# A change to a kernel

A Trainium2 kernel in raw Bass. Each change is traced through the code before it is run; then its result is given, and at the end why.

## The inputs

From the reference program:

~~~python
D_MODEL = 1024
BATCH = 1
SEQ = 256
DEPTH = 2
GRID_W = 64
CTX_LEN = 256
HEAD_DIM = 64
Q_BLOCK = 128
ROPE_THETA = 10000.0
EPS = 1e-6
MIX_HALF = D_MODEL // 2
NA_HEADS = MIX_HALF // HEAD_DIM
NA_WIN_R = 8
NA_WIN_C = 16
DA_VDIM = 2 * HEAD_DIM
DA_HEADS = MIX_HALF // DA_VDIM
GQA_Q_HEADS = MIX_HALF // HEAD_DIM
GQA_KV_HEADS = GQA_Q_HEADS // 4
HY_WIDTH = MIX_HALF
HY_EMB_DIM = 33
HY_FILTER_ORDER = 64
HY_FAST_DECAY = 0.3
HY_SLOW_DECAY = 1.5
HY_DECAY_TARGET = 1e-2
FFN_HIDDEN = ((8 * D_MODEL // 3 + 255) // 256) * 256
NA_WIDTH = NA_HEADS * HEAD_DIM
DA_QK_WIDTH = DA_HEADS * 2 * HEAD_DIM
DA_V_WIDTH = DA_HEADS * DA_VDIM
EVEN_IN = 3 * NA_WIDTH + 2 * DA_QK_WIDTH + DA_V_WIDTH
EVEN_MIX = NA_WIDTH + DA_V_WIDTH
GQA_Q_WIDTH = GQA_Q_HEADS * HEAD_DIM
GQA_KV_WIDTH = GQA_KV_HEADS * HEAD_DIM
ODD_IN = GQA_Q_WIDTH + 2 * GQA_KV_WIDTH + 3 * HY_WIDTH
ODD_MIX = GQA_Q_WIDTH + HY_WIDTH
N_EVEN = (DEPTH + 1) // 2
N_ODD = DEPTH // 2
F32 = jnp.float32
NSA_HEADS = 8
def setup_inputs(seed=0):
    out = dict(first_inputs(seed))
    for name, value in second_inputs(seed + 1).items():
        if name != "x":
            out[name + "_2"] = value
    return out
def setup_inputs(seed=0):
    import zlib
    import numpy as np
    out = dict(_drawn_inputs(seed))
    spreads = {}
    factors = {'na_q_gain': 6.885,
     'na_k_gain': 7.295,
     'na_rpb': 8.0,
     'da_q_gain': 4.63,
     'da_k_gain': 4.161,
     'da_lambda_k1': 4.857,
     'da_lambda_q2': 5.088,
     'da_lambda_k2': 8.0,
     'gqa_q_gain': 8.0,
     'gqa_k_gain': 8.0,
     'hy_freq': 6.996,
     'rel_bias_2': 4.897,
     'ev_mix_norm_2': 7.458,
     'nsa_q_norm_2': 8.0,
     'nsa_k_norm_2': 8.0,
     'nsa_cmp_pos_2': 8.0,
     'mla_cq_norm_2': 8.0,
     'mla_ckv_norm_2': 8.0,
     'mla_q_norm_2': 8.0,
     'mla_k_norm_2': 8.0,
     'ev_ffn_norm_2': 3.776,
     'od_ffn_norm_2': 23.208,
     'moe_b_router_2': 58.768,
     'od_mix_norm_2': 4.102}
    for name, (base, spread) in spreads.items():
        noise = np.random.default_rng([zlib.crc32(name.encode()), seed]).standard_normal(out[name].shape)
        drawn = base * np.exp(spread * noise) if base else spread * noise
        out[name] = jnp.asarray(drawn.astype(out[name].dtype))
    for name, factor in factors.items():
        out[name] = (out[name] * factor).astype(out[name].dtype)
    return out
~~~

## The kernel

This version passes the check below. Parts that the changes do not touch are left out, as marked.

~~~python
from contextlib import ExitStack
import math
import numpy as np
import concourse.bass as bass
from concourse import mybir
F32 = mybir.dt.float32
F32R = mybir.dt.float32r
ALU = mybir.AluOpType
ACT = mybir.ActivationFunctionType
AX = mybir.AxisListType
P = 128
D = 1024
KT = D // P
TOK = 256
TT = 2 * TOK
GRID_W = 64
# ... lines 17 to 23 left out
N_CMP, CMP_STRIDE, CMP_BLOCK = 15, 16, 32
BUCKETS = 32
MLA_QK, MLA_NOPE, MLA_ROPE = 96, 64, 32
# ... lines 27 to 47 left out
    ("hb", 3), ("hfreq", 1), ("hw1", 64), ("hw2", 64), ("hw3", 64), ("relb", 8), ("ev_norm", 8),
    ("nsa_q", 1), ("nsa_k", 3), ("pos", 32), ("cw2k", 256), ("cw2v", 128), ("cq_n", 2), ("ckv_n", 1),
    ("mla_q", 1), ("mla_k", 1), ("eff_norm", 8), ("od_norm", 8), ("of_norm", 8), ("convw", 24),
    ("router", 64), ("brouter", 8),
]
# ... lines 53 to 59 stand in the diff
    at, out = 0, {}
    for name, n in table:
        out[name] = (at, at + n)
        at += n
    return out, at
PCOL, NPAR = columns(PARAMS)
CCOL, NCON = columns(CONSTS)
class Signal:
    def __init__(self, sem):
        self.sem, self.base = sem, 0
    def at(self, k):
        return self.sem, self.base + k
    def advance(self, n):
        self.base += n
class Chain:
    def __init__(self, sem):
        self.sem, self.base = sem, 0
    def step(self, eng, ins):
        ins.then_inc(self.sem, 1)
        self.base += 1
        eng.wait_ge(self.sem, self.base)
class Machine:
    def __init__(self, nc, stack, dram):
        self.nc, self.dram = nc, dram
        def sb(name, shape):
            return stack.enter_context(nc.sbuf_tensor(name, shape, F32))
# ... lines 86 to 90 left out
        self.bias = sb("bias", [P, 16 * TOK])
        self.par = sb("par", [P, NPAR])
        self.con = sb("con", [P, NCON])
# ... lines 94 to 97 left out
        self.zeros = self.bias[:, NE * TOK:NE * TOK + 512]
        self.bank = [stack.enter_context(nc.psum_tensor(f"bank{i}", [P, 512], F32)) for i in range(8)]
        self.product_ready = signal("product_ready")
# ... lines 101 to 143 left out
        self.table_stored = signal("table_stored")
        self.rpb_cleared = signal("rpb_cleared")
        self.rpb_loaded = signal("rpb_loaded")
        self.rpb_stored = signal("rpb_stored")
        self.bias_loaded = signal("bias_loaded")
# ... lines 149 to 160 left out
        self.cleared = signal("cleared")
        self.row_ready = signal("row_ready")
        self.row_copied = signal("row_copied")
# ... lines 164 to 168 left out
        self.product_used_by = {"scalar": signal("product_used_by_scalar"), "vector": signal("product_used_by_vector")}
        self.rpb_rows = nc.dram_tensor("rpb_rows", (64, 56, P), F32, kind="Internal")
# ... lines 171 to 173 left out
        self.vstep = Chain(stack.enter_context(nc.semaphore("vector_step")))
# ... lines 175 to 181 left out
    def open_scratch(self):
        def sb(name, width):
            return self.scratch.enter_context(self.nc.sbuf_tensor(f"{name}{self.chunk}", [P, width], F32))
        self.work = sb("work", 24 * TT)
        self.vals = sb("vals", 4 * D)
        self.scr = sb("scr", 12 * TT)
    def close_scratch(self):
        self.scratch.close()
    def p(self, name, i=0, n=None, rows=P):
        a, b = PCOL[name]
        return self.par[0:rows, a + i:(a + i + n) if n else b]
    def c(self, name, i=0, n=None, rows=P):
        a, b = CCOL[name]
        return self.con[0:rows, a + i:(a + i + n) if n else b]
    def slot(self, k):
        return self.ring[:, (self.chunk + k) % RING, :]
# ... lines 198 to 203 left out
    def refill(self, sp, frees):
        for k, (signal, value) in enumerate(frees):
# ... lines 206 to 208 left out
def product_stage(m, items, frees):
    nc = m.nc
    with nc.Block(no_gpsimd_drain=True) as block:
        @block.sync
        def _(sp):
            m.refill(sp, [(m.product_ready, k) for k in frees])
        @block.tensor
        def _(pe):
            for i, (chunks, multiply, _, _) in enumerate(items):
                for k in chunks:
                    m.wait_chunk(pe, k)
                if i >= 6:
                    pe.wait_ge(*m.product_used_by[items[i - 6][2]].at(count(items, i - 6)))
                multiply(pe, m.bank[i % 6]).then_inc(m.product_ready.sem, 1)
        @block.scalar
        def _(act):
            for i, (_, _, engine, take) in enumerate(items):
                if engine == "scalar":
                    act.wait_ge(*m.product_ready.at(i + 1))
                    take(act, m.bank[i % 6]).then_inc(m.product_used_by["scalar"].sem, 1)
        @block.vector
        def _(dve):
            for i, (_, _, engine, take) in enumerate(items):
                if engine == "vector":
                    dve.wait_ge(*m.product_ready.at(i + 1))
                    take(dve, m.bank[i % 6]).then_inc(m.product_used_by["vector"].sem, 1)
    m.product_ready.advance(len(items))
    for engine in ("scalar", "vector"):
        m.product_used_by[engine].advance(sum(it[2] == engine for it in items))
    m.chunk += len(frees)
def count(items, i):
    return sum(it[2] == items[i][2] for it in items[:i + 1])
def norm_stage(m, tokens, gain, shift):
    nc = m.nc
    halves = tokens // TOK
    sq = m.scr[:, 0:2 * TT].rearrange("p (b t) -> p b t", b=2)
    root, rstd = m.scr[:, 2 * TT:2 * TT + tokens], m.scr[:, 3 * TT:3 * TT + tokens]
    with nc.Block(no_gpsimd_drain=True) as block:
        @block.scalar
        def _(act):
# ... lines 249 to 253 left out
            act.activation(root, m.bank[0][:, 0:tokens], ACT.Sqrt, bias=m.c("eps"), scale=1.0 / D)\
               .then_inc(m.norm_root.sem, 1)
            if shift is not None:
                for k in range(KT):
                    for f in range(halves):
                        act.wait_ge(*m.norm_scaled.at(halves * k + f + 1))
                        hk = m.h[:, k, f * TOK:(f + 1) * TOK]
                        act.activation(hk, hk, ACT.Identity, bias=shift(k, f)).then_inc(m.h_ready.sem, 1)
# ... lines 262 to 268 left out
        def _(dve):
            dve.wait_ge(*m.norm_root.at(1))
            m.vstep.step(dve, dve.reciprocal(rstd, root))
# ... lines 272 to 282 left out
def project_stage(m, tiles, frees, ones, inv_width, clear=()):
    nc = m.nc
    n = len(tiles)
    sq = m.scr[:, 0:2 * TT].rearrange("p (b t) -> p b t", b=2)
    root = m.scr[:, 2 * TT:4 * TT].rearrange("p (b t) -> p b t", b=2)
    rstd = m.scr[:, 4 * TT:6 * TT].rearrange("p (b t) -> p b t", b=2)
    side = m.scr[:, 6 * TT:8 * TT].rearrange("p (b t) -> p b t", b=2)
    whole = m.scr[:, 8 * TT:11 * TT].rearrange("p (b t) -> p b t", b=3)
    for i, t in enumerate(tiles):
        t["split"] = isinstance(t["out"], tuple)
        t["normed"] = whole[:, i % 3, 0:t["cols"]] if t["split"] else t["out"]
    turned = [i for i in range(n) if tiles[i]["turn"]]
    nth = {i: k for k, i in enumerate(turned)}
    with nc.Block(no_gpsimd_drain=True) as block:
        @block.sync
        def _(sp):
# ... lines 299 to 308 stand in the diff
                if i < n:
                    for k in tiles[i]["chunks"]:
                        m.wait_chunk(pe, k)
                    if i >= 3:
                        pe.wait_ge(*m.tile_normed.at(i - 2))
                    tiles[i]["multiply"](pe, m.bank[i % 3]).then_inc(m.product_ready.sem, 1)
# ... lines 315 to 320 left out
                              sq[0:t["rows"], b, 0:t["cols"]], start=True, stop=True).then_inc(m.sums_ready.sem, 1)
# ... lines 322 to 330 left out
        def _(act):
            for i in range(n + 1):
                if i < n:
                    t, b = tiles[i], i % 2
                    act.wait_ge(*m.product_ready.at(i + 1))
# ... lines 336 to 339 left out
                if i >= 1:
# ... lines 341 to 344 left out
                    act.activation(root[0:t["rows"], b, 0:t["cols"]], m.bank[3 + b][0:t["rows"], 0:t["cols"]],
                                   ACT.Sqrt, bias=m.c("eps", rows=t["rows"]), scale=inv_width)\
                       .then_inc(m.root_ready.sem, 1)
        @block.vector
        def _(dve):
            for i in range(n + 3):
                if i < n:
# ... lines 352 to 354 left out
                    m.vstep.step(dve, dve.reciprocal(rstd[0:r, b, 0:w], root[0:r, b, 0:w]))
# ... lines 356 to 366 left out
                if 0 <= j < n and tiles[j]["turn"]:
# ... lines 368 to 372 left out
                    wide = lambda ap: ap[0:r, :].unsqueeze(1).to_broadcast([r, g, TOK])
# ... lines 374 to 376 left out
                    m.vstep.step(dve, dve.tensor_tensor(three(x[:, 0:w]), three(x[:, 0:w]), wide(cos), ALU.mult))
                    if not t["split"]:
                        last = dve.tensor_tensor(x[:, 0:w], x[:, 0:w], side[0:r, q % 2, 0:w], ALU.add)
                    else:
                        for o, lo, hi in ((t["out"][0], 0, 64), (t["out"][1], 64, P)):
                            last = dve.tensor_tensor(o[lo:hi, 0:w], x[lo:hi, 0:w], side[lo:hi, q % 2, 0:w], ALU.add)
# ... lines 383 to 385 left out
    m.product_ready.advance(n)
# ... lines 387 to 392 left out
    m.cleared.advance(len(clear))
    m.chunk += len(frees)
def attention_stage(m, units):
    nc = m.nc
    steps = [(u, b) for u, unit in enumerate(units) for b in range(len(unit["branches"]))]
    branch = [units[u]["branches"][b] for u, b in steps]
    maps = [(i, mp) for i, br in enumerate(branch) for mp in br["maps"]]
    of_step = [[s for s, (j, _) in enumerate(maps) if j == i] for i in range(len(steps))]
    n_steps, n_maps = len(steps), len(maps)
    NB, NT, NS = 6, 3, 3
    probs = m.scr[:, 0:NB * TT].rearrange("p (b t) -> p b t", b=NB)
    turned = m.scr[:, NB * TT:(NB + NT) * TT].rearrange("p (b t) -> p b t", b=NT)
    diag = m.scr[:, (NB + NT) * TT:(NB + NT) * TT + NB * P].rearrange("p (b t) -> p b t", b=NB)
# ... lines 406 to 409 left out
    with nc.Block(no_gpsimd_drain=True) as block:
        @block.tensor
        def _(pe):
            for i in range(n_steps + 3):
# ... lines 414 to 420 left out
                if 2 <= i <= n_steps + 1:
# ... lines 422 to 425 left out
                    for k, (lo, size, _) in enumerate(branch[j]["keys"]):
# ... lines 427 to 480 left out
                ins = dve.tensor_tensor_reduce(probs[:, s % NB, 0:w], score_bank(s)[:, 0:w], mp["bias"], -1.0, BIG,
                                               ALU.add, ALU.min, first)
# ... lines 483 to 530 left out
class Split:
    def __init__(self, m, stack, tag, hidden, tokens=TOK):
        def sb(name, shape, kind=F32R):
            return stack.enter_context(m.nc.sbuf_tensor(f"{name}_{tag}", shape, kind))
# ... lines 535 to 550 left out
    def multiply(self, pe, out, u, w0, high, low, start, stop):
        b = u % UNITS
        w = slice(w0 * P, (w0 + 1) * P)
        pe.matmul(out, self.w_high[:, b, w], high, start=start, stop=False)
        pe.matmul(out, self.w_high[:, b, w], low, start=False, stop=False)
        return pe.matmul(out, self.w_low[:, b, w], high, start=False, stop=stop)
def unit_width(u, ups):
    return D if u < ups else FE
def ffn_stage(m, name, seq, layer, gate):
# ... lines 560 to 569 left out
    with nc.Block(no_gpsimd_drain=True) as block:
# ... lines 571 to 648 left out
        def _(dve):
# ... lines 650 to 653 left out
            def outer_taps(j, turns):
# ... lines 655 to 657 left out
                dve.scalar_tensor_tensor(out=c[:, 1:TOK], in0=g[:, 0:TOK - 1], scalar=tap(at, 0), in1=c[:, 1:TOK],
                                         op0=ALU.mult, op1=ALU.add).then_inc(m.conv_half.sem, 1)
# ... lines 660 to 688 left out
            def add(k):
# ... lines 690 to 723 left out
        last = add_residual(dve, m, bank[:, f * TOK:(f + 1) * TOK], k, f * TOK, gate and gate(k, f))
    return last
def split_stage(m, tag, tokens, items, place=()):
# ... lines 727 to 733 left out
    with nc.Block(no_gpsimd_drain=True) as block:
# ... lines 735 to 738 left out
        def _(pe):
            for i, (n, _) in enumerate(items):
                if i >= 6:
                    pe.wait_ge(*m.product_used_by["vector"].at(i - 5))
# ... lines 743 to 764 left out
        def _(dve):
            def take(i):
                dve.wait_ge(*m.unit_done.at(ends[i]))
                items[i][1](dve, m.bank[i % 6], own).then_inc(m.product_used_by["vector"].sem, 1)
# ... lines 769 to 873 left out
        last = pe.matmul(m.bank[b][:, :], m.c("ident"), m.zeros, start=False, stop=True)
# ... lines 875 to 919 left out
class Own:
    def __init__(self, m, stack):
        def sb(name, shape, kind=F32R):
            return stack.enter_context(m.nc.sbuf_tensor(f"own_{name}", shape, kind))
# ... lines 924 to 979 left out
        last = pe.matmul(s.chunk_out(c), m.c("ident"), m.zeros[:, 0:256], start=True, stop=True)
# ... lines 981 to 1033 left out
        last = pe.matmul(m.bank[b][:, :], m.c("ident"), m.zeros, start=False, stop=True)
# ... lines 1035 to 1083 left out
            last = dve.tensor_scalar(s.place[:, t, :], m.c("iota"), column(2, t, e), column(0, t, e),
                                     ALU.is_equal, ALU.mult)
# ... lines 1086 to 1119 left out
                    last = dve.tensor_scalar(s.shared[:, t, :], m.c("iota"), column(2, t, e), column(1, t, e),
                                             ALU.is_equal, ALU.mult)
# ... lines 1122 to 1134 left out
def route_stage(m):
    nc = m.nc
    sc = m.scr
# ... lines 1138 to 1141 left out
    before = sc[:, 1600:1600 + P]
    count = sc[:, 1800:1801]
    top, pick = sc[:, 96:100].rearrange("p (i t) -> p i t", i=2), sc[:, 100:104].rearrange("p (i t) -> p i t", i=2)
    gap, ratio, one, w0, w1 = (sc[:, 104 + 2 * i:106 + 2 * i] for i in range(5))
# ... lines 1146 to 1148 left out
    with nc.Block(no_gpsimd_drain=True) as block:
# ... lines 1150 to 1178 left out
        def _(dve):
            dve.wait_ge(*m.route_pe.at(1))
            m.vstep.step(dve, dve.tensor_tensor(
                logit, m.bank[0][:, 0:16].rearrange("p (t e) -> p t e", t=2),
                m.p("brouter").unsqueeze(1).to_broadcast([P, 2, 8]), ALU.add))
            prio = m.c("prio").unsqueeze(1).to_broadcast([P, 2, 8])
            wide = lambda ap: ap.unsqueeze(2).to_broadcast([P, 2, 8])
            for i, src in enumerate((logit, rest)):
                m.vstep.step(dve, dve.reduce_max(top[:, i, :], src, AX.X))
                m.vstep.step(dve, dve.tensor_tensor(tmp, src, wide(top[:, i, :]), ALU.is_equal))
                m.vstep.step(dve, dve.tensor_tensor(tmp, tmp, prio, ALU.mult))
                m.vstep.step(dve, dve.reduce_max(pick[:, i, :], tmp, AX.X))
                m.vstep.step(dve, dve.tensor_tensor(hit[i], tmp, wide(pick[:, i, :]), ALU.is_equal))
                if i == 0:
                    m.vstep.step(dve, dve.scalar_tensor_tensor(out=rest, in0=hit[0], scalar=NEG, in1=logit,
                                                               op0=ALU.mult, op1=ALU.add))
            dve.tensor_tensor(gap, top[:, 1, :], top[:, 0, :], ALU.subtract).then_inc(m.route_dve.sem, 1)
            m.vstep.step(dve, dve.tensor_copy(select, m.c("ident", 0, 8, rows=8).unsqueeze(2)
                                              .to_broadcast([8, NE, P])))
            m.vstep.step(dve, dve.tensor_scalar(before, m.c("causal", P, P), 0.0, None, ALU.is_lt))
            m.vstep.step(dve, dve.memset(m.routing[:, :], 0.0))
            dve.tensor_tensor(chosen, hit[0], hit[1], ALU.add).then_inc(m.mask_ready.sem, 1)
            dve.wait_ge(*m.tok_norm.at(1))
            m.vstep.step(dve, dve.tensor_scalar(one, ratio, 1.0, None, ALU.add))
            m.vstep.step(dve, dve.reciprocal(w0, one))
            m.vstep.step(dve, dve.tensor_tensor(w1, ratio, w0, ALU.mult))
            m.vstep.step(dve, dve.tensor_tensor(tmp, hit[0], wide(w0), ALU.mult))
            m.vstep.step(dve, dve.tensor_tensor(hit[1], hit[1], wide(w1), ALU.mult))
            dve.tensor_tensor(weight, tmp, hit[1], ALU.add).then_inc(m.route_dve.sem, 1)
            dve.wait_ge(*m.ranks_ready.at(1))
            m.vstep.step(dve, dve.tensor_copy(rank, m.bank[6][:, 0:16].rearrange("p (t e) -> p t e", t=2)))
            m.vstep.step(dve, dve.reduce_max(count, m.bank[7][:, 0:8], AX.X))
            m.vstep.step(dve, dve.tensor_copy(m.most[:, :], count))
# ... lines 1212 to 1214 left out
            for b in range(4):
                m.vstep.step(dve, dve.tensor_copy(m.bias[:, b * 512:(b + 1) * 512], m.bank[2 + b][:, :]))
            m.vstep.step(dve, dve.memset(m.bias[:, NE * TOK:NE * TOK + 512], 0.0))
# ... lines 1218 to 1220 left out
def setup_stage(m):
# ... lines 1222 to 1225 left out
    with nc.Block(no_gpsimd_drain=True) as block:
        @block.sync
        def _(sp):
            sp.dma_start(m.par[:, :], m.dram["par"]).then_inc(m.setup_dma.sem, 16)
            sp.dma_start(m.con[:, :], m.dram["con"]).then_inc(m.setup_dma.sem, 16)
# ... lines 1231 to 1235 left out
        def _(pool):
            pool.memset(pad, 0.0).then_inc(m.rpb_cleared.sem, 1)
            pool.memset(m.vals[:, 2048:2304], 0.0).then_inc(m.cleared.sem, 1)
        @block.scalar
        def _(act):
            act.wait_ge(*m.rpb_cleared.at(1))
            act.dma_start(pad[:, 48:79], m.dram["rpb"]).then_inc(m.rpb_loaded.sem, 16)
# ... lines 1243 to 1257 stand in the diff
            act.activation(silu_c, m.p("c").rearrange("p (k s) -> p k s", k=KT), ACT.Silu).then_inc(m.silu_c.sem, 1)
            act.wait_ge(*m.table_ready.at(1))
            act.dma_start(m.dist_rows.ap().rearrange("c h j -> h c j"), table.unsqueeze(1).to_broadcast([8, P, 512]))\
# ... lines 1261 to 1267 stand in the diff
            pe.matmul(m.bank[7][0:8, :], m.p("relb", rows=32), early[0:32, 0:512], start=True, stop=True)\
              .then_inc(m.setup_pe.sem, 1)
            pe.wait_ge(*m.setup_dve.at(1))
            pe.matmul(m.bank[6][:, 0:2], m.c("ones", rows=64), lam, start=True, stop=True).then_inc(m.setup_pe.sem, 1)
        @block.vector
        def _(dve):
            dve.wait_ge(*m.setup_dma.at(64))
            lams = m.p("lam", rows=64).rearrange("p (a b) -> p a b", a=2)
            dve.tensor_tensor(lam, lams[:, :, 0], lams[:, :, 1], ALU.mult).then_inc(m.setup_dve.sem, 1)
            for name, s in (("na_q", 0.125), ("da_q", 0.125), ("gqa_q", 0.125), ("nsa_q", 0.125),
                            ("mla_q", MLA_QK ** -0.5), ("subln", 1.0 - LAM_INIT)):
                m.vstep.step(dve, dve.tensor_scalar(m.p(name), m.p(name), s, None, ALU.mult))
            dve.wait_ge(*m.setup_pe.at(1))
            dve.tensor_tensor(table, m.bank[7][0:8, :], early[0:8, 512:1024], ALU.add).then_inc(m.table_ready.sem, 1)
# ... lines 1282 to 1294 stand in the diff
      .then_inc(m.ada_landed[g % ADA_RING].sem, 16)
def modulation_stage(m, layer):
# ... lines 1297 to 1302 stand in the diff
        @block.sync
        def _(sp):
            for g in range(first + ADA_RING, min(4 * n, first + 2 * n + ADA_RING)):
                sp.wait_ge(*m.row_ready.at((g - first - ADA_RING) // 2 + 1))
                load_ada(m, sp, g)
            if layer:
                for g in range(RING):
# ... lines 1310 to 1318 stand in the diff
                        pe.wait_ge(m.ada_landed[g % ADA_RING].sem, 16 * (g // ADA_RING + 1))
                    w = m.work[:, g % ADA_RING * 2048 + k % 4 * 512:g % ADA_RING * 2048 + (k % 4 + 1) * 512]
# ... lines 1321 to 1338 stand in the diff
                                                m.p("b_ada", 48 * layer, 48).unsqueeze(2).to_broadcast([P, 48, 2]),
# ... lines 1340 to 1345 stand in the diff
def feature_tile(m, k, tokens):
    def multiply(pe, bank):
        w = m.slot(k // 2)[:, k % 2 * D:(k % 2 + 1) * D]
        for j in range(KT):
            last = pe.matmul(bank[:, 0:tokens], w[:, j * P:(j + 1) * P], m.h[:, j, 0:tokens],
                             start=(j == 0), stop=(j == KT - 1))
        return last
    return multiply
def tile_chunks(k):
    return [k // 2] if k % 2 == 0 else []
def token_product(m, t, weights, width):
    def multiply(pe, bank):
        for k in range(KT):
            last = pe.matmul(bank[:, 0:width], m.h[:, k, t * P:(t + 1) * P], weights(k),
                             start=(k == 0), stop=(k == KT - 1))
        return last
    return multiply
def copy_to(dst, rows=P):
    return lambda act, bank: act.activation(dst, bank[0:rows, 0:dst.shape[-1]], ACT.Copy)
def move_to(dst, rows=P):
    return lambda dve, bank: dve.tensor_copy(dst, bank[0:rows, 0:dst.shape[-1]])
def half(h):
    return 64 * (h % 2), 64 * (h % 2) + 64
def other_halves(q):
    n = q.shape[1]
    return [q[64:P, 0:n:2, :], q[0:64, 1:n:2, :]]
def even_mixer(m):
# ... lines 1373 to 1378 left out
    project_stage(m, [dict(multiply=feature_tile(m, i, TT), chunks=tile_chunks(i), rows=P, cols=TT,
# ... lines 1380 to 1383 left out
                  clear=other_halves(q))
    items = []
    for s in range(2):
        for t in range(4):
            weights = lambda k, s=s: m.slot(2 * s + k // 4)[:, k % 4 * 512:(k % 4 + 1) * 512]
            items.append(([2 * s, 2 * s + 1] if t == 0 else [], token_product(m, t, weights, 512),
                          "scalar" if t % 2 else "vector",
                          (copy_to if t % 2 else move_to)(v[:, t, s * 512:(s + 1) * 512])))
    product_stage(m, items, [4, 4, 8, 8])
    na = m.bias[:, :].rearrange("p (h t k) -> p h t k", h=8, t=2)
    units = []
    for context in range(2):
        first = context * TOK
        for h in range(8):
            a, b = half(h)
            for t in range(2):
                q0 = first + t * P
                units.append(dict(rows=(a, b), out=m.h[a:b, h // 2, q0:q0 + P], branches=[dict(
                    maps=[dict(q=q[:, h, q0:q0 + P], k=keys[:, h // 2, first:TT], n=TT - first,
                               bias=None if context else na[:, h, t, :], weight=None)],
                    keys=[(k * P, P, v[:, 2 * context + k, h * 64:(h + 1) * 64]) for k in range(4 - 2 * context)])]))
        for h in range(4):
            for t in range(2):
                q0 = first + t * P
                units.append(dict(rows=(0, P), out=m.h[:, 4 + h, q0:q0 + P], branches=[dict(
                    maps=[dict(q=q[:, 8 + 2 * h + i, q0:q0 + P], k=keys[:, 4 + h, first:TT], n=TT - first, bias=None,
# ... lines 1410 to 1413 left out
    sq = m.scr[:, 0:4 * TT].rearrange("p (i t) -> p i t", i=4)
    root = m.scr[:, 4 * TT:8 * TT].rearrange("p (i t) -> p i t", i=4)
    rstd = m.scr[:, 8 * TT:12 * TT].rearrange("p (i t) -> p i t", i=4)
    with nc.Block(no_gpsimd_drain=True) as block:
        @block.scalar
        def _(act):
            for i in range(4):
                act.activation(sq[:, i, :], m.h[:, 4 + i, :], ACT.Square).then_inc(m.squares_ready.sem, 1)
            for i in range(4):
                act.wait_ge(*m.sums_ready.at(i + 1))
                act.activation(root[:, i, :], m.bank[i][:, :], ACT.Sqrt, bias=m.c("eps"), scale=1.0 / P)\
# ... lines 1425 to 1432 left out
        def _(dve):
            for i in range(4):
                dve.wait_ge(*m.root_ready.at(i + 1))
                m.vstep.step(dve, dve.reciprocal(rstd[:, i, :], root[:, i, :]))
# ... lines 1437 to 1441 left out
def odd_mixer(m):
    nc = m.nc
    wk = m.work
    q = wk[:, 0:2048].rearrange("p (i t) -> p i t", i=8)
    kd = wk[:, 2048:3072].rearrange("p (g t) -> p g t", g=2)
    v = wk[:, 3072:3584].rearrange("p (t c) -> p t c", t=4)
    hy = wk[:, 3584:6656].rearrange("p (i t) -> p i t", i=12)
    filt = wk[:, 6656:8704].rearrange("p (i c) -> p i c", i=4)
    zt = wk[:, 8704:9728].rearrange("p (t c) -> p t c", t=2)
    spec = wk[:, 9728:11776].rearrange("p (i c) -> p i c", i=4)
    rnorm = wk[:, 11776:12288]
    turn = (m.c("rot64"), m.c("cos"), m.c("sin"), TOK)
    tiles = [dict(multiply=feature_tile(m, i, TOK), chunks=tile_chunks(i), rows=P, cols=TOK, gain=m.p("gqa_q"),
                  out=(q[:, 2 * i, :], q[:, 2 * i + 1, :]), turn=turn) for i in range(4)]
    tiles += [dict(multiply=feature_tile(m, 4 + g, TT), chunks=tile_chunks(4 + g), rows=P, cols=TT,
                   gain=m.p("gqa_k"), out=kd[:, g, :], turn=turn) for g in range(2)]
    project_stage(m, tiles, [2, 4, 6], m.c("ones64"), 1.0 / HEAD, clear=other_halves(q))
    items = [([0] if t == 0 else [], token_product(m, t, lambda k: m.slot(0)[:, k * P:(k + 1) * P], P), "scalar",
              copy_to(v[:, t, :])) for t in range(4)]
    for i in range(12):
        def conv(dve, bank, i=i):
# ... lines 1463 to 1483 left out
def hyena_filter(m, filt, rnorm):
# ... lines 1485 to 1494 left out
    layer = [(m.p("hw1", rows=33), m.c("zT", rows=33)), (m.p("hw2", rows=64), act_out), (m.p("hw3", rows=64), act_out)]
    with nc.Block(no_gpsimd_drain=True) as block:
# ... lines 1497 to 1532 left out
        def _(dve):
            step = lambda ins: m.vstep.step(dve, ins)
            for i in range(3):
                dve.wait_ge(*m.hyena_pe.at(i + 1))
                step(dve.tensor_scalar(arg, m.bank[0][0:64, 0:TOK], m.p("hb", i, 1, rows=64),
                                       m.p("hfreq", rows=64), ALU.add, ALU.mult))
                step(dve.tensor_scalar(rnd, arg, 1.0 / (2 * math.pi), ROUND, ALU.mult, ALU.add))
                step(dve.tensor_scalar(rnd, rnd, -ROUND, None, ALU.add))
                step(dve.scalar_tensor_tensor(out=arg, in0=rnd, scalar=-TWO_PI_HI, in1=arg, op0=ALU.mult, op1=ALU.add))
                step(dve.scalar_tensor_tensor(out=arg, in0=rnd, scalar=-TWO_PI_LO, in1=arg, op0=ALU.mult, op1=ALU.add))
                dve.tensor_scalar(red, arg, 3.1415925, -3.1415925, ALU.min, ALU.max).then_inc(m.hyena_dve.sem, 1)
            dve.wait_ge(*m.hyena_pe.at(4))
            for t in range(2):
                dve.tensor_tensor(fwd[:, t, :], m.bank[1 + 2 * t][:, :], decay[:, t, :], ALU.mult)
                step(dve.scalar_tensor_tensor(out=bwd[:, t, :], in0=m.bank[2 + 2 * t][:, :], scalar=m.c("row0", t, 1),
                                              in1=decay[:, t, :], op0=ALU.mult, op1=ALU.mult))
            dve.tensor_tensor(even[:, :, :], fwd[:, :, :], bwd[:, :, :], ALU.add)
# ... lines 1550 to 1558 left out
def hyena_convolve(m, hy, filt, zt, spec):
    nc = m.nc
    z = hy[:, 8:12, :]
    zc = m.scr[:, 0:1024].rearrange("p (i c) -> p i c", i=2)
    zs = m.scr[:, 1024:2048].rearrange("p (i c) -> p i c", i=2)
    tmp = m.scr[:, 2048:3072].rearrange("p (i c) -> p i c", i=2)
    dft = m.slot(1)
    with nc.Block(no_gpsimd_drain=True) as block:
# ... lines 1567 to 1591 left out
        def _(dve):
            step = lambda ins: m.vstep.step(dve, ins)
# ... lines 1594 to 1607 left out
            dve.tensor_tensor(spec[:, 2:4, :], spec[:, 2:4, :], tmp, ALU.add).then_inc(m.hyena_dve.sem, 1)
            dve.wait_ge(*m.hyena_pe.at(3))
            for i in range(4):
                step(dve.scalar_tensor_tensor(out=m.h[:, 4 + i, 0:TOK], in0=z[:, i, :], scalar=m.p("hskip", i, 1),
                                              in1=m.bank[6 + i // 2][:, i % 2 * TOK:(i % 2 + 1) * TOK],
                                              op0=ALU.mult, op1=ALU.add))
# ... lines 1614 to 1617 left out
def nsa_mla_mixer(m):
    nc = m.nc
    wk = m.work
    q = wk[:, 10240:12288].rearrange("p (i t) -> p i t", i=8)
    ks = wk[:, 1024:1536].rearrange("p (g t) -> p g t", g=2)
    kw = wk[:, 1536:2048].rearrange("p (g t) -> p g t", g=2)
    vsw = wk[:, 2048:2560].rearrange("p (t c) -> p t c", t=2)
    kc = wk[:, 2560:2590]
    vc = wk[0:N_CMP, 2624:2752].rearrange("p (g c) -> p g c", g=2)
# ... lines 1627 to 1634 stand in the diff
    km = wk[0:MLA_QK, 7168:9216].rearrange("p (i t) -> p i t", i=4)
    vm = wk[:, 9216:10240].rearrange("p (t c) -> p t c", t=2)
    gains = [m.p("nsa_q")] * 4 + [m.p("nsa_k", 1, 1)] * 2 + [m.p("nsa_k", 2, 1)] * 2
# ... lines 1638 to 1644 stand in the diff
    for t in range(2):
        items.append(([], token_product(m, t, lambda k: misc(k)[:, 0:24], 24), "scalar",
                      lambda act, bank, t=t: act.activation(wk[:, 4864 + 24 * t:4888 + 24 * t], bank[:, 0:24],
                                                            ACT.Sigmoid)))
    def rope_key(pe, bank):
# ... lines 1650 to 1653 left out
    items.append(([], rope_key, "vector", move_to(kr, rows=MLA_ROPE)))
    for i in range(4):
        def spread(dve, bank, i=i):
            for par in range(2):
                a, b = half(par)
                pos = m.par[a:b, PCOL["pos"][0] + 16 * (i // 2):PCOL["pos"][0] + 16 * (i // 2) + 16]
                last = dve.tensor_tensor(blocks[a:b, i // 2, :, i % 2, :],
                                         strided(bank, a, b, par, [(2, 16), (CMP_STRIDE, N_CMP)]),
                                         pos.unsqueeze(2).to_broadcast([64, 16, N_CMP]), ALU.add)
            return last
        items.append((tile_chunks(i) and [2 + i // 2], feature_tile(m, 4 + i, TOK), "vector", spread))
    for t in range(2):
# ... lines 1666 to 1681 stand in the diff
            last = pe.matmul(bank[:, 0:2 * N_CMP], w[:, i, :], hid[:, 0, i, :], start=(i == 0), stop=(i == 1))
        return last
    def value_out(g):
        def multiply(pe, bank):
            w = m.p("cw2v").rearrange("p (i c) -> p i c", i=2)
            for i in range(2):
                last = pe.matmul(bank[0:N_CMP, 0:64], hid[:, 1, i, g * N_CMP:(g + 1) * N_CMP], w[:, i, :],
                                 start=(i == 0), stop=(i == 1))
            return last
        return [], multiply, "vector", take_value(g)
    def take_value(g):
        def take(dve, bank):
            dve.tensor_scalar(gate_c[:, g, :], gate[:, g, :, 0], m.c("valid", g, 1), None, ALU.mult)
            return dve.tensor_copy(vc[:, g, :], bank[0:N_CMP, 0:64])
        return take
    product_stage(m, [value_out(0), value_out(1)], [])
    project_stage(m, [dict(multiply=key_out, chunks=[], rows=P, cols=2 * N_CMP, gain=m.p("nsa_k", 0, 1), out=kc,
                           turn=None)], [], m.c("ones64"), 1.0 / HEAD)
    latent_norm(m, cq, ckv)
    uq = m.slot(0)[:, 0:1536].rearrange("p (i c) -> p i c", i=2)
    uk, uv = m.slot(0)[:, 1536:2048], m.slot(0)[:, 2048:2560]
    mturn = (m.c("rot96", rows=MLA_QK)[:, 0:MLA_QK], m.c("mcos"), m.c("msin"), 2 * TOK)
    def query(pair):
        def multiply(pe, bank):
            for s in range(2):
                h = 2 * pair + s
                for i in range(2):
                    last = pe.matmul(bank[0:MLA_QK, s * TOK:(s + 1) * TOK], uq[:, i, h * MLA_QK:(h + 1) * MLA_QK],
                                     cq[:, i, :], start=(i == 0), stop=(i == 1))
            return last
        return multiply
    def key(pair):
        def multiply(pe, bank):
            for s in range(2):
                h = 2 * pair + s
                pe.matmul(bank[0:64, s * TOK:(s + 1) * TOK], uk[:, h * 64:(h + 1) * 64], ckv, start=True, stop=True)
                last = pe.matmul(bank[64:96, s * TOK:(s + 1) * TOK], m.c("ident", 0, 32, rows=32), kr,
                                 start=True, stop=True)
            return last
        return multiply
    tiles = [dict(multiply=(query if i < 4 else key)(i % 4), chunks=[0] if i == 0 else [], rows=MLA_QK, cols=TT,
# ... lines 1723 to 1725 left out
    def value(t):
        def multiply(pe, bank):
            return pe.matmul(bank[:, :], ckv[:, t * P:(t + 1) * P], uv, start=True, stop=True)
        return [], multiply, "scalar", copy_to(vm[:, t, :])
    product_stage(m, [value(0), value(1)], [2])
    bq = m.bias[:, :].rearrange("p (h t k) -> p h t k", h=8, t=2)
    units = []
    for h in range(8):
        a, b = half(h)
        g = h // 4
        for t in range(2):
            qh, n = q[:, h, t * P:(t + 1) * P], (t + 1) * P
            branches = [dict(maps=[dict(q=qh, k=kc[:, g * N_CMP:(g + 1) * N_CMP], n=N_CMP,
                                        bias=bq[:, h, t, CMP_BLOCK - 1:TOK:CMP_STRIDE], weight=gate_c[:, t, h:h + 1])],
                             keys=[(0, N_CMP, vc[:, g, :])])]
            for s, k in enumerate((ks, kw)):
                branches.append(dict(maps=[dict(q=qh, k=k[:, g, 0:n], n=n, bias=bq[:, h, t, 0:n],
# ... lines 1743 to 1746 left out
    for h in range(8):
        a, b = half(h)
        for t in range(2):
# ... lines 1750 to 1752 left out
            units.append(dict(rows=(a, b), out=m.h[a:b, 4 + h // 2, t * P:(t + 1) * P], branches=[dict(
                maps=[dict(q=qm[:, h // 2, at + t * P:at + (t + 1) * P], k=km[:, h // 2, at:at + n], n=n, bias=mask,
# ... lines 1755 to 1757 left out
def strided(bank, a, b, first, dims):
    base = bank[a:b, first:first + 1]
    return bass.AP(base.tensor, base.offset, [base.ap[0]] + [[step, n] for step, n in dims])
def latent_norm(m, cq, ckv):
    nc = m.nc
    sq = m.scr[:, 0:768].rearrange("p (i t) -> p i t", i=3)
    root = m.scr[:, 1024:1536].rearrange("p (i t) -> p i t", i=2)
    rstd = m.scr[:, 2048:2560].rearrange("p (i t) -> p i t", i=2)
    parts = [cq[:, 0, :], cq[:, 1, :], ckv]
    with nc.Block(no_gpsimd_drain=True) as block:
        @block.scalar
        def _(act):
# ... lines 1770 to 1772 left out
            for i, n in enumerate((2 * P, P)):
                act.activation(root[:, i, :], m.bank[0][:, i * TOK:(i + 1) * TOK], ACT.Sqrt, bias=m.c("eps"),
# ... lines 1775 to 1783 left out
        def _(dve):
            dve.wait_ge(*m.root_ready.at(2))
            m.vstep.step(dve, dve.reciprocal(rstd, root))
            for i, gain in enumerate((m.p("cq_n", 0, 1), m.p("cq_n", 1, 1), m.p("ckv_n"))):
# ... lines 1788 to 1794 left out
def conv_mixer(m):
    items = []
    for k in range(KT):
        def convolve(dve, bank, own, k=k):
            pad, u, conv = own
            step = lambda ins: m.vstep.step(dve, ins)
# ... lines 1801 to 1807 left out
            step(dve.scalar_tensor_tensor(out=conv[:, :], in0=v[:, 1:TOK + 1], scalar=w(1), in1=conv[:, :],
                                          op0=ALU.mult, op1=ALU.add))
            return dve.scalar_tensor_tensor(out=conv[:, :], in0=v[:, 0:TOK], scalar=w(0), in1=conv[:, :],
                                            op0=ALU.mult, op1=ALU.add)
        def gate(dve, bank, own, k=k):
            dve.wait_ge(*m.product_used_by["vector"].at(2 * k + 1))
            last = dve.tensor_tensor(m.h[:, k, 0:TOK], bank[:, 0:TOK], own[2][:, :], ALU.mult)
            return last
        items += [(2, convolve), (1, gate)]
    split_stage(m, "conv", TOK, items, [("pad", [P, 2, TOK + 2]), ("u", [P, TOK]), ("conv", [P, TOK])])
def load_distance_bias(m):
    bq = m.bias[:, :].rearrange("p (h t k) -> p h t k", h=8, t=2)
# ... lines 1820 to 1825 stand in the diff
def finish_distance_bias(m):
    with m.nc.Block(no_gpsimd_drain=True) as block:
        @block.scalar
        def _(act):
            act.wait_ge(*m.bias_loaded.at(32))
# ... lines 1831 to 1836 left out
def build(nc, dram):
    with ExitStack() as stack:
        m = Machine(nc, stack, dram)
        def column(layer, part):
            return lambda k, f: m.mod[:, layer * 48 + part * 8 + k, f:f + 1]
# ... lines 1842 to 1886 left out
def constants():
    f = np.float32
    con = {n: np.zeros((P, b - a), f) for n, (a, b) in CCOL.items()}
    i = np.arange(P)
    con["ident"][i, i] = 1
    con["ones"][:] = 1
    con["ones64"][:] = (i[:, None] // HEAD == i[None, :] // HEAD)
    con["ones96"][:MLA_QK, :MLA_QK] = 1
    even = np.arange(0, P, 2)
    con["rot64"][even + 1, even] = -1
    con["rot64"][even, even + 1] = 1
    r = MLA_NOPE + np.arange(MLA_ROPE // 2)
    con["rot96"][r + 16, r] = -1
    con["rot96"][r, r + 16] = 1
    t = np.arange(TOK)
    n_pairs = HEAD // 4
    inv = f(10000.0) ** (-np.arange(n_pairs, dtype=f) / f(n_pairs))
    ang = np.concatenate([(t // GRID_W).astype(f)[:, None] * inv, (t % GRID_W).astype(f)[:, None] * inv], 1)
    pair = (i % HEAD) // 2
    con["cos"][:], con["sin"][:] = np.cos(ang).T[pair], np.sin(ang).T[pair]
    inv = f(10000.0) ** (-np.arange(16, dtype=f) / f(16))
    ang = t.astype(f)[:, None] * inv[None, :]
    con["mcos"][:MLA_NOPE] = 1
    con["mcos"][MLA_NOPE:MLA_QK] = np.tile(np.cos(ang).T, (2, 1))
    con["msin"][MLA_NOPE:MLA_QK] = np.tile(np.sin(ang).T, (2, 1))
    c = i % GRID_W
    start = np.clip(c - 8, 0, GRID_W - 16)
    k = np.arange(GRID_W)
    con["namask"][:] = np.where((k >= start[:, None]) & (k < start[:, None] + 16), 0, NEG)
    con["causal"][:, P:] = np.where(i[None, :] <= i[:, None], 0, NEG)
    tl = np.linspace(0.0, 1.0, TOK, dtype=f)
    w = (f(2.0 * math.pi) * t.astype(f) / f(TOK)).astype(f)
    fr = np.linspace(1e-4, 15, 16, dtype=f)
    arg = (fr[:, None] * w[None, :]).astype(f)
    con["zT"][:33] = np.concatenate([tl[None], np.cos(arg), -np.sin(arg)], 0)
    con["valid"][:] = (i[:, None] + np.array([0, P]) >= CMP_BLOCK - 1)
    con["row0"][:] = 1
# ... lines 1924 to 1929 stand in the diff
    dist = TOK - 1 - np.arange(512)
    nf = np.maximum(dist, 16).astype(f)
    large = 16 + (np.log(nf / f(16)) / f(math.log(128 / 16)) * f(16)).astype(np.int32)
    bucket = np.where(dist < 16, np.maximum(dist, 0), np.minimum(large, BUCKETS - 1))
    early[bucket, np.arange(512)] = (dist >= 0)
# ... lines 1935 to 1941 left out
    return (np.concatenate([con[n] for n, _ in CONSTS], 1), early,
# ... lines 1943 to 1958 left out
def lay_out(v):
    con, early, decay, dft = constants()
    cols = lambda a: a.reshape(-1, P).T
    two = lambda a: np.concatenate([a, a])[:, None]
    par = np.zeros((P, NPAR), np.float32)
    def put(name, a):
        a = np.asarray(a)
        s = PCOL[name][0]
        par[:a.shape[0], s:s + a.reshape(a.shape[0], -1).shape[1]] = a.reshape(a.shape[0], -1)
# ... lines 1968 to 2002 left out
    at = np.cumsum([0, 512] + [128] * 6 + [24, 256, 128, 32])
# ... lines 2004 to 2006 left out
    last = widen(np.concatenate([tiles(nckv)[0], moving(np.concatenate([ng, nkr], 1))], 1), 2048)
    group = lambda *ws: pairs(np.concatenate([tiles(w) for w in ws]))
    data = {
        "x": np.concatenate([v["x"][0], v["ctx"][0]], 0).T.reshape(KT, P, TT).transpose(1, 0, 2).reshape(P, KT * TT),
        "par": par, "con": con, "early": early, "rpb": v["na_rpb"][0][:, 4:11, :].reshape(56, 31),
# ... lines 2012 to 2050 left out
~~~

## The check

Each version is built for the chip and then run in the instruction-level simulator with its race detector on. The run must end, and the outputs must be finite and agree with the reference within bounds. A version can fail by a data race, a semaphore race, a deadlock, NaN or inf, wrong values, a read of memory that it has not written, or a refusal by the build. The simulator fills memory that was never written with NaN and refuses most reads of bytes that still belong to an earlier tile.

## Change 1, to the kernel above

~~~diff
--- before.py
+++ after.py
@@ -53,7 +53,7 @@
 CONSTS = [
     ("ident", P), ("ones", P), ("ones64", P), ("ones96", P), ("rot64", P), ("rot96", P),
     ("cos", TOK), ("sin", TOK), ("mcos", TOK), ("msin", TOK), ("namask", GRID_W), ("causal", 2 * P),
-    ("zT", TOK), ("valid", 2), ("row0", 2), ("eps", 1), ("iota", P), ("zero", TOK), ("prio", 8), ("fold", 2),
+    ("zT", TOK), ("valid", 2), ("row0", 2), ("eps", 1), ("iota", P), ("fold30", 2 * N_CMP), ("zero", TOK), ("prio", 8), ("fold", 2),
 ]
 EARLY = [("onehot", 512), ("tabmask", 512)]
 def columns(table):
@@ -299,10 +299,9 @@
             m.refill(sp, [(m.product_ready, k) for k in frees])
         @block.gpsimd
         def _(pool):
-            for ap in clear:
+            for i, ap in enumerate(clear):
                 pool.memset(ap, 0.0).then_inc(m.cleared.sem, 1)
-            if clear:
-                pool.wait_ge(*m.cleared.at(len(clear)))
+                pool.wait_ge(*m.cleared.at(i + 1))
         @block.tensor
         def _(pe):
             for i in range(n + 3):
@@ -1243,15 +1242,6 @@
             act.wait_ge(*m.rpb_loaded.at(16))
             act.dma_start(m.rpb_rows.ap().rearrange("c r j -> r c j"), pad.unsqueeze(1).to_broadcast([56, 64, P]))\
                .then_inc(m.rpb_stored.sem, 16)
-            act.wait_ge(*m.rpb_stored.at(16))
-            na = m.bias[:, :].rearrange("p (h t r c) -> p h t r c", h=8, t=2, r=4)
-            for t in range(2):
-                for par in range(2):
-                    r = 2 * t + par
-                    for h in range(8):
-                        act.dma_start(na[64 * par:64 * par + 64, h, t, :, :],
-                                      bass.AP(m.rpb_rows, h * 896 + (3 - r) * P + 63,
-                                              [[56 * P - 1, 64], [P, 4], [1, GRID_W]])).then_inc(m.bias_loaded.sem, 16)
             act.wait_ge(*m.setup_dma.at(64))
             act.wait_ge(*m.cleared.at(1))
             silu_c = m.vals[:, 2048:2304].rearrange("p (k s) -> p k s", k=KT)[:, :, 0:2]
@@ -1261,7 +1251,7 @@
                .then_inc(m.table_stored.sem, 16)
             act.wait_ge(*m.setup_pe.at(2))
             act.activation(m.small[:, 38:40], m.bank[6][:, 0:2], ACT.Exp).then_inc(m.silu_c.sem, 1)
-            act.wait_ge(*m.table_stored.at(16))
+            act.wait_ge(*m.rpb_stored.at(16))
         @block.tensor
         def _(pe):
             pe.wait_ge(*m.setup_dma.at(64))
@@ -1282,13 +1272,8 @@
             dve.wait_ge(*m.silu_c.at(2))
             m.vstep.step(dve, dve.tensor_tensor(m.small[:, 40:41], m.small[:, 39:40], m.small[:, 38:39], ALU.subtract))
             m.vstep.step(dve, dve.tensor_scalar(m.small[:, 41:42], m.small[:, 40:41], -LAM_INIT, None, ALU.add))
-            dve.wait_ge(*m.bias_loaded.at(512))
-            rows = m.bias[:, :].rearrange("p (g c) -> p g c", c=GRID_W)
-            m.vstep.step(dve, dve.tensor_tensor(rows, rows, m.c("namask").unsqueeze(1).to_broadcast([P, 64, GRID_W]),
-                                                ALU.add))
     m.setup_pe.advance(2)
     m.setup_dve.advance(1)
-    m.bias_loaded.advance(512)
     m.cleared.advance(1)
 def load_ada(m, sp, g):
     sp.dma_start(m.work[:, g % ADA_RING * 2048:(g % ADA_RING + 1) * 2048], m.dram["ada"][g])\
@@ -1297,6 +1282,7 @@
     nc = m.nc
     silu_c = m.vals[:, 2048:2304].rearrange("p (k s) -> p k s", k=KT)
     row = m.scr[:, 0:6 * D]
+    na = m.bias[:, :].rearrange("p (h t r c) -> p h t r c", h=8, t=2, r=4)
     n = 6 * D // 512
     first = layer * 2 * n
     with nc.Block(no_gpsimd_drain=True) as block:
@@ -1310,9 +1296,13 @@
                     m.load_chunk(sp, g)
         @block.tensor
         def _(pe):
+            def fold(i):
+                pe.wait_ge(*m.row_copied.at(i + 1))
+                for q in range(4 * i, 4 * i + 4):
+                    last = pe.matmul(m.bank[4][:, 2 * q:2 * q + 2], row[:, q * P:(q + 1) * P], m.c("fold"),
+                                     start=True, stop=True)
+                return last
             for i in range(n):
-                if i >= 4:
-                    pe.wait_ge(*m.row_copied.at(i - 3))
                 for k in range(KT):
                     g = first + 2 * i + k // 4
                     if k % 4 == 0:
@@ -1321,18 +1311,27 @@
                     q = 32 * (k % 4)
                     last = pe.matmul(m.bank[i % 4][q:q + 32, :], silu_c[:, k, :], w, start=(k < 4), stop=(k >= 4))
                 last.then_inc(m.row_ready.sem, 1)
-            pe.wait_ge(*m.row_copied.at(n))
-            for i in range(48):
-                last = pe.matmul(m.bank[4][:, 2 * i:2 * i + 2], row[:, i * P:(i + 1) * P], m.c("fold"),
-                                 start=True, stop=True)
-            last.then_inc(m.product_ready.sem, 1)
+                if i >= 1:
+                    fold(i - 1)
+            fold(n - 1).then_inc(m.product_ready.sem, 1)
         @block.scalar
         def _(act):
             for i in range(n):
                 act.wait_ge(*m.row_ready.at(i + 1))
                 act.activation(row[:, i * 512:(i + 1) * 512], m.bank[i % 4][:, :], ACT.Copy).then_inc(m.row_copied.sem, 1)
+                if layer == 0:
+                    for load in range(3 * i, min(3 * i + 3, 32)):
+                        t, par, h = load // 16, load // 8 % 2, load % 8
+                        act.dma_start(na[64 * par:64 * par + 64, h, t, :, :],
+                                      bass.AP(m.rpb_rows, h * 896 + (3 - 2 * t - par) * P + 63,
+                                              [[56 * P - 1, 64], [P, 4], [1, GRID_W]])).then_inc(m.bias_loaded.sem, 16)
         @block.vector
         def _(dve):
+            if layer:
+                dve.wait_ge(*m.bias_loaded.at(512))
+                rows = m.bias[:, :].rearrange("p (g c) -> p g c", c=GRID_W)
+                m.vstep.step(dve, dve.tensor_tensor(rows, rows, m.c("namask").unsqueeze(1)
+                                                    .to_broadcast([P, 64, GRID_W]), ALU.add))
             dve.wait_ge(*m.product_ready.at(1))
             mod = m.mod[:, 48 * layer:48 * layer + 48, :]
             m.vstep.step(dve, dve.tensor_tensor(mod, m.bank[4][:, 0:96].rearrange("p (i s) -> p i s", s=2),
@@ -1340,6 +1339,8 @@
                                                 ALU.add))
             for i in (8, 32):
                 dve.tensor_scalar(mod[:, i:i + 8, :], mod[:, i:i + 8, :], 1.0, None, ALU.add)
+    if layer:
+        m.bias_loaded.advance(512)
     m.row_ready.advance(n)
     m.row_copied.advance(n)
     m.product_ready.advance(1)
@@ -1627,8 +1628,10 @@
     cq = wk[:, 2752:3264].rearrange("p (i t) -> p i t", i=2)
     ckv = wk[:, 3264:3520]
     kr = wk[0:MLA_ROPE, 3520:3776]
-    blocks = wk[:, 3776:4736].rearrange("p (s j g c) -> p s j g c", s=2, j=16, g=2)
-    hid = wk[:, 4736:4856].rearrange("p (s i c) -> p s i c", s=2, i=2)
+    padded = wk[:, 3776:4800].rearrange("p (s j c) -> p s j c", s=2, j=16)
+    blocks = padded[:, :, :, 0:2 * N_CMP].rearrange("p s j (g c) -> p s j g c", g=2)
+    partial = m.scr[:, 0:2 * TOK].rearrange("p (s c) -> p s c", s=2)
+    hid = wk[:, 4928:5048].rearrange("p (s i c) -> p s i c", s=2, i=2)
     gate = wk[:, 4864:4912].rearrange("p (t h b) -> p t h b", t=2, b=3)
     gate_c = wk[:, 4912:4928].rearrange("p (t h) -> p t h", t=2)
     qm = wk[0:MLA_QK, 5120:7168].rearrange("p (i t) -> p i t", i=4)
@@ -1638,7 +1641,7 @@
     outs = [(q[:, 2 * i, :], q[:, 2 * i + 1, :]) for i in range(4)] + [ks[:, g, :] for g in range(2)] + [kw[:, g, :] for g in range(2)]
     project_stage(m, [dict(multiply=feature_tile(m, i, TOK), chunks=tile_chunks(i), rows=P, cols=TOK, gain=gains[i],
                            out=outs[i], turn=None) for i in range(8)], [2, 4, 6, 8], m.c("ones64"), 1.0 / HEAD,
-                  clear=other_halves(q))
+                  clear=other_halves(q) + [padded[:, :, :, 2 * N_CMP:]])
     items = [(tile_chunks(i), feature_tile(m, i, TOK), "scalar", copy_to(cq[:, i, :] if i < 2 else ckv))
              for i in range(3)]
     misc = lambda k: m.slot(1)[:, D + k * 56:D + (k + 1) * 56]
@@ -1666,16 +1669,23 @@
         items.append(([4] if t == 0 else [], token_product(m, t, lambda k: m.slot(4)[:, k * TOK:(k + 1) * TOK], TOK),
                       "scalar", copy_to(vsw[:, t, :])))
     product_stage(m, items, [2, 6, 8, 10, 12])
-    def compress(s, i):
+    def compress(s):
         def multiply(pe, bank):
             for j in range(16):
-                w = m.slot(2 * s + j // 8)[:, j % 8 * TOK + i * P:j % 8 * TOK + (i + 1) * P]
-                last = pe.matmul(bank[:, 0:2 * N_CMP], w, blocks[:, s, j, :, :].rearrange("p g c -> p (g c)"),
-                                 start=(j == 0), stop=(j == 15))
+                w = m.slot(2 * s + j // 8)[:, j % 8 * TOK:(j % 8 + 1) * TOK]
+                q = 32 * (j % 4)
+                last = pe.matmul(bank[q:q + 32, 0:TOK], padded[:, s, j, :], w, start=(j < 4), stop=(j >= 12))
             return last
-        return ([2 * s, 2 * s + 1] if i == 0 else [], multiply, "scalar",
+        return [2 * s, 2 * s + 1], multiply, "vector", move_to(partial[:, s, :])
+    def add_up(s, i):
+        def multiply(pe, bank):
+            if i == 0:
+                pe.wait_ge(*m.product_used_by["vector"].at(s + 1))
+            return pe.matmul(bank[:, 0:2 * N_CMP], partial[:, s, i * P:(i + 1) * P], m.c("fold30"),
+                             start=True, stop=True)
+        return ([], multiply, "scalar",
                 lambda act, bank: act.activation(hid[:, s, i, :], bank[:, 0:2 * N_CMP], ACT.Gelu_apprx_tanh))
-    product_stage(m, [compress(s, i) for s in range(2) for i in range(2)], [2, 2, 4, 4])
+    product_stage(m, [compress(0), compress(1)] + [add_up(s, i) for s in range(2) for i in range(2)], [1, 1, 2, 2])
     def key_out(pe, bank):
         w = m.p("cw2k").rearrange("p (i c) -> p i c", i=2)
         for i in range(2):
@@ -1820,6 +1830,7 @@
     with m.nc.Block(no_gpsimd_drain=True) as block:
         @block.scalar
         def _(act):
+            act.wait_ge(*m.table_stored.at(16))
             for t in range(2):
                 act.dma_start(bq[:, :, t, :], bass.AP(m.dist_rows, TOK - 1 - t * P, [[8 * 512 - 1, P], [512, 8], [1, TOK]]))\
                    .then_inc(m.bias_loaded.sem, 16)
@@ -1924,6 +1935,7 @@
     con["row0"][0, 0] = 0
     con["eps"][:] = EPS
     con["iota"][:] = i
+    con["fold30"][:] = (i[:, None] % 32 == np.arange(2 * N_CMP)[None, :])
     con["prio"][:] = np.arange(8, 0, -1)
     con["fold"][:] = (i[:, None] % 32 == np.arange(2)[None, :])
     early = np.zeros((P, 1024), f)
~~~

### Trace

1. Hunks, in order.
 - `CONSTS` gains `fold30`, 30 columns. `con` grows by 120 bytes per partition, and later offsets shift by name.
 - `project_stage` waits after each pool memset on `cleared`.
 - `setup_stage` loses the wait on `rpb_stored` before the 32 bias DMAs, the DMAs themselves, the final wait on `table_stored`, the DVE mask add and `bias_loaded.advance(512)`. It gains a closing wait on `rpb_stored`.
 - `modulation_stage` folds each row into bank 4 inside the loop, issues bias DMAs in layer 0, and adds the mask in layer 1.
 - `nsa_mla_mixer` gets `padded` (work 3776:4800), `partial` (scr 0:512), `hid` at 4928:5048, a third clear, and a two-step compression.
 - `load_distance_bias` waits on `table_stored`.
 - `constants` fills `fold30`.

2. `fold30`. `con["fold30"][:] = (i[:, None] % 32 == np.arange(2 * N_CMP)[None, :])` is [128, 30], and the table entry is 30 wide. Setup loads all of `con` and waits `setup_dma.at(64)`. Every reader goes through `CCOL`, so the shift is consistent. The 120 bytes cannot be set against a total, since ring and other widths are left out.

3. `cleared`. With three clears the pool increments then waits 1, 2, 3 from the base, and `m.cleared.advance(len(clear))` adds 3. With `clear=()` nothing runs. Each wait can be met only by the pool's own increments so far.

4. Does the in-loop fold keep banks 0 to 3 safe without the old `row_copied.at(i - 3)`? n = 12.
 - Trip 0 fills bank 0 and does not fold. Trip 1 fills bank 1, then `fold(0)` waits `row_copied` 1.
 - Trip 4 rewrites bank 0, which needs copy 1. `fold(2)`, at the end of trip 3, already waited for 3.
 - Trip 11 rewrites bank 3, needing copy 8; `fold(9)` waited for 10.
 ACT needs only `row_ready.at(i + 1)`, incremented before `fold(i - 1)`, so there is no cycle. The last call, `fold(11)`, covers q 44 to 47, columns 88:96 of bank 4.

5. Is bank 4 right? Each two-column matmul has `start=True, stop=True`. The Trainium skill's PSUM page says that a first matmul clears bits, not data, over its bank, and nothing later accumulates there, so earlier columns remain. DVE reads the bank only after `product_ready`, on the last matmul; matmuls complete in order.

6. Bias DMAs. Trip 0 issues loads 0, 1, 2; trip 5 issues 15, 16, 17; trip 10 issues 30 and 31; trip 11 has an empty range. That is 32 loads, 512 counts. Load 17: t = 1, par = 0, h = 1, row offset 3 - 2 = 1, equal to the old 3 - r with r = 2. `rpb_rows` was stored before, because ACT ends setup with `rpb_stored.at(16)`. Layer 1's DVE waits `bias_loaded.at(512)` before the mask add, then the base advances 512; `finish_distance_bias` waits 32 beyond that. Layer 1 prefetches chunks `range(RING)` from zero, which suggests that it runs before the mixers; the calls themselves are left out. Within the printed lines the mask add is ordered.

7. Waits that went with the removed lines. `pad` is the source of the `rpb_rows` DMA, and its wait moved to the end of setup, so it is safe afterwards. The other is
 `act.dma_start(m.dist_rows.ap()..., table.unsqueeze(1)...)` incrementing `table_stored`. Formerly `act.wait_ge(*m.table_stored.at(16))` closed setup. Now the first wait is in `load_distance_bias`. The DRAM side is still ordered: `dist_rows` is read after that wait. What of the SBUF source, `table`, 8 partitions by 512 columns, written by DVE in setup?

8. The definition of `table` is in the left-out lines at 1222 to 1225, so its address is not printed. What the printed code says of candidates:
 - `row = m.scr[:, 0:6 * D]` is 6144 columns, and scr is `12 * TT` = 6144, so layer 0's first ACT copies sweep that whole buffer.
 - vals holds `silu_c` at 2048:2304; its size, `4 * D`, equals the 4 by 1024 values that `even_mixer` writes to `v`, so vals looks like that destination.
 - work holds the ada ring and later the mixers' tensors.
 - `m.h` is rewritten by the norms.
 - `m.bias` is improbable: the old setup was already loading all 4096 columns while the table was being made.
 The bias is reused by the distance table only after the first mixer has read its mask, so `load_distance_bias` should come after these rewrites.

9. Could another wait stand in? `rpb_stored` belongs to an earlier DMA. `bias_loaded` reaching 512 concerns later DMAs of the same ACT queue; the DMA page states that completion is not FIFO per issuing engine, which leaves open whether they cover this one. Block ends synchronise engines; the printed code has no wait there for this DMA. So for a `table` in a buffer rewritten before `load_distance_bias`, no wait on `table_stored` stands between its read and the rewrite. Only a buffer reserved for it would be safe.

10. Compression. `padded` is 2 x 16 x 32 = 1024 columns, ending at 4800; the gate is at 4864:4912, `gate_c` at 4912:4928, `hid` at 4928:5048, and `qm` starts at 5120. No overlap. `spread` writes columns 0:30 of each j; the clear writes 30:32. All 32 stationary columns are therefore written, by blocks earlier than the product stage that reads them.

11. `compress(s)`: j = 0 to 3 start quadrants 0, 32, 64, 96; j = 4 accumulates in quadrant 0; j = 12 to 15 stop. The bits are per bank and quadrant, so the four groups are independent. The output is [32, 256] fp32, 1 KiB. `move_to(partial[:, s, :])` copies 256 columns on 128 partitions.

12. `add_up`: items 2 to 5 use banks 2 to 5, and six items reuse no bank. At i = 0 PE waits `product_used_by["vector"].at(s + 1)`; the vector items are 0 and 1, giving counts 1 and 2. The product of `partial` with `fold30` sums rows 32a + c into column c, giving [128, 30] as before. Frees `[1, 1, 2, 2]` match the last reads of chunks 0, 1 and 2, 3. `scr` 0:512 has no other user in that stage.

13. Weighing. Folding, bias loads, masks and compression all close. What stays open is the lost completion wait on the DMA that reads `table`: every visible shared buffer is rewritten before the remaining wait. The address is unprinted, so this is a likely rather than certain fault. If `table` has its own space the version should pass, the riskiest access then being the mask add, closed by `bias_loaded.at(512)`. The forecast leans to a data race between the table's DMA read and a later write.

Verdict before the run: it fails with a data race (chance of passing: 46 in 100).

### Result

The version passed the check.

## Why change 1 passed

A near version failed with a data race:

~~~text
RaceCondition: Serialization hazard (Pool instruction with Q7 core 0 writing SBUF partitions 64-79 then Pool instruction with Q7 core 4 writing SBUF partitions 64-79): the earlier instruction is Pool instruction #11 and engine Pool is only synchronized with Pool instructions through #10 when the current instruction issues; two Q7 cores both reading, or both writing, the same 16 SBUF partitions at the same time can corrupt data and hang the Pool engine (seen on trn2 hardware). Make the Pool engine wait for the earlier instruction's completion before it issues the current one.
Earlier instruction:
[cut]
~~~

From that version to this one:

~~~diff
--- before.py
+++ after.py
@@ -300,8 +300,7 @@
         @block.gpsimd
         def _(pool):
-            for ap in clear:
+            for i, ap in enumerate(clear):
                 pool.memset(ap, 0.0).then_inc(m.cleared.sem, 1)
-            if clear:
-                pool.wait_ge(*m.cleared.at(len(clear)))
+                pool.wait_ge(*m.cleared.at(i + 1))
         @block.tensor
         def _(pe):
~~~

The tightest place is the pool loop of `project_stage`, where the change adds a third clear to the two of `other_halves(q)`. `q[64:P, ...]` starts at partition 64, so Q7 core 0 writes partitions 64-79. `q[0:64, ...]` starts at 0 and stays below 64. The new `padded[:, :, :, 2 * N_CMP:]` spans all 128 partitions from 0, so core 4 writes 64-79.

The deciding rule comes from the message: two Q7 cores both writing the same 16 partitions must be separated by a wait for the earlier instruction. The GPSIMD page agrees that consecutive Pool instructions are no barrier between cores.

The near version waits once, after the loop, so the first and third memsets are unordered. Its message gives core 0 then core 4 on 64-79, with Pool synchronised only through #10. Of the printed clears in this loop only the first and third meet in that way, so #11 is the first; the message does not name the operands.

Here `pool.wait_ge(*m.cleared.at(i + 1))` stands inside the loop, so memset 1 completes before memset 2 issues. In the kernel before the change the single late wait sufficed for these two clears, because they share no partitions.

The folds, bias counts and compression sums recount as the trace has them.

The trace in hindsight. The forecast was wrong. Step 13 rested it on `table`, after step 8 had said that its address is not printed. Step 8 listed buffers that might hold it, and step 9 called only "a buffer reserved for it" safe. An early enough wait, or no rewrite before `act.wait_ge(*m.table_stored.at(16))` in `load_distance_bias`, would serve as well. The print showed no write to `table` after its DMA, so it supported a doubt and no fault. Step 13's claim that every visible shared buffer is rewritten before the remaining wait was therefore unsupported, since the order of the calls in `build` is left out as well. Step 13 also named the mask add as the riskiest access, where the third clear was the closer one. The detector reports no such race in this version; no run on a chip is shown.

Step 3 visited the decisive loop but looked only at `cleared` counts. It never asked why the wait moved inside `for i, ap in enumerate(clear)`. The start partitions were printed: 64 and 0 in `other_halves`, and 0 over 128 partitions for `padded`. Those show two cores meeting on 64-79 and the new wait separating them.

To carry over. When a Pool memset is added to a series, work out from each operand's start partition which Q7 core writes which 16 partitions, and check for a completion wait wherever different cores meet on the same ones.
